# A change to a kernel

A Trainium2 kernel in Tile. Each change is traced through the code before it is run; then its result is given, and at the end why.

## The inputs

From the reference program:

~~~python
D_MODEL = 1024
BATCH = 1
SEQ = 1024
DEPTH = 1
GDN_HEADS = 4
GDN_HEAD_DIM = 128
GDN_WIDTH = GDN_HEADS * GDN_HEAD_DIM
GDN_CONV = 4
GDN_CHUNK = 64
DIL_HEADS = 8
DIL_HEAD_DIM = 64
DIL_WIDTH = DIL_HEADS * DIL_HEAD_DIM
DIL_PATTERNS = ((128, 1), (512, 4), (2048, 16))
BAND_BLOCK = 128
MIX_WIDTH = GDN_WIDTH + DIL_WIDTH
IN_COLS = 3 * GDN_WIDTH + GDN_WIDTH + 2 * GDN_HEADS + 3 * DIL_WIDTH
D_FF = 2816
FFN_CONV = 3
EPS = 1e-6
kernel_name = "hymba_gdn_dilated_convffn"
_drawn_inputs = setup_inputs
def setup_inputs(seed: int = 0) -> dict:
    key = jax.random.key(seed)
    ks = jax.random.split(key, 14)
    f32 = jnp.float32
    x = jax.random.normal(ks[0], (BATCH, SEQ, D_MODEL), f32)
    norm1_w = 1.0 + 0.02 * jax.random.normal(ks[1], (DEPTH, D_MODEL), f32)
    w_in = jax.random.normal(ks[2], (DEPTH, D_MODEL, IN_COLS), f32) * D_MODEL ** -0.5
    conv_qkv_w = jax.random.normal(ks[3], (DEPTH, GDN_CONV, 3 * GDN_WIDTH), f32) * GDN_CONV ** -0.5
    a_log = jnp.log(jax.random.uniform(ks[4], (DEPTH, GDN_HEADS), f32, 1.0, 16.0))
    dt = jnp.exp(jax.random.uniform(ks[5], (DEPTH, GDN_HEADS), f32, math.log(1e-3), math.log(1e-1)))
    dt_bias = dt + jnp.log(-jnp.expm1(-dt))
    gdn_norm_w = 1.0 + 0.02 * jax.random.normal(ks[6], (DEPTH, GDN_HEAD_DIM), f32)
    w_out = jax.random.normal(ks[7], (DEPTH, MIX_WIDTH, D_MODEL), f32) * MIX_WIDTH ** -0.5
    norm2_w = 1.0 + 0.02 * jax.random.normal(ks[8], (DEPTH, D_MODEL), f32)
    w_up = jax.random.normal(ks[9], (DEPTH, D_MODEL, 2 * D_FF), f32) * D_MODEL ** -0.5
    ffn_conv_w = jax.random.normal(ks[10], (DEPTH, FFN_CONV, 2 * D_FF), f32) * FFN_CONV ** -0.5
    w_down = jax.random.normal(ks[11], (DEPTH, D_FF, D_MODEL), f32) * D_FF ** -0.5
    final_norm_w = 1.0 + 0.02 * jax.random.normal(ks[12], (D_MODEL,), f32)
    return {"x": x, "norm1_w": norm1_w, "w_in": w_in, "conv_qkv_w": conv_qkv_w,
            "a_log": a_log, "dt_bias": dt_bias, "gdn_norm_w": gdn_norm_w, "w_out": w_out,
            "norm2_w": norm2_w, "w_up": w_up, "ffn_conv_w": ffn_conv_w, "w_down": w_down,
            "final_norm_w": final_norm_w}
def setup_inputs(seed=0):
    import zlib
    import numpy as np
    out = dict(_drawn_inputs(seed))
    spreads = {}
    factors = {'norm1_w': 3.633, 'gdn_norm_w': 6.476, 'norm2_w': 12.03, 'final_norm_w': 8.342}
    for name, (base, spread) in spreads.items():
        noise = np.random.default_rng([zlib.crc32(name.encode()), seed]).standard_normal(out[name].shape)
        drawn = base * np.exp(spread * noise) if base else spread * noise
        out[name] = __import__('jax').numpy.asarray(drawn.astype(out[name].dtype))
    for name, factor in factors.items():
        out[name] = (out[name] * factor).astype(out[name].dtype)
    return out
~~~

## The kernel

This version passes the check below. Parts that the changes do not touch are left out, as marked.

~~~python
import numpy as np
from contextlib import ExitStack
import concourse.bass as bass
import concourse.tile as tile
from concourse import mybir
F32 = mybir.dt.float32
F32R = mybir.dt.float32r
AF = mybir.ActivationFunctionType
OP = mybir.AluOpType
AX = mybir.AxisListType
PSUM = bass.MemoryType.PSUM
DRAM = bass.MemoryType.DRAM
P = 128
S = 1024
KT = 8
H = 4
NCH = 8
FT = 22
NEG = -1.0e30
APART = 0.5
EPS = 1e-6
SLOTS = {"kT": 2, "kU": 2, "dv": 2, "dw": 2, "kt": 4, "uy": 5, "qa": 4, "ev": 2, "go": 2, "Xa": 7, "Xb": 9}
TURNS = {"kT*": ("kT", "kU"), "dv*": ("dv", "dw"), "X": ("Xa",) * 7 + ("Xb",) * 9}
HTAGS = ("kU", "kU", "dw", "dw", "kt", "kt", "kt", "kt", "uy", "uy", "uy", "uy", "uy", "qa", "qa", "qa", "qa",
         "ev", "ev", "go", "go") + ("Xa",) * 7
R1TAGS = ("kU", "kt", "qa", "uy", "kt", "qa", "uy", "ev", "kU", "dw", "uy")
R2TAGS = ("kt", "kt", "uy", "uy", "qa", "qa", "ev", "go", "go", "dw", "Xa")
PTAGS = ("Xb",) * 9 + ("Xa",) * 2
TOKEN = "pe"
SLACK = 3.0
HOP = 0.5
ASLACK = 1.2
MSLACK = 1.5
PSLACK = 0.5
TSLACK = 0.8, 1.5
MGAP = 0.6
DENSE = ([("k", 3), ("a", 0, 0), ("a", 0, 1)] + [(c, h) for h in range(4) for c in "qv"] + [("a", 0, 2)]
         + [("a", p, i) for p in (1, 2, 3) for i in range(3)] + [("z", h) for h in range(4)])
class Weave:
    def __init__(self):
        self.pe = 0.0
        self.free = {}
        self.ready = {}
        self.made = {}
        self.used = {}
        self.rings = {}
        self.streams = []
        self.done = set()
    def add(self, level, gen):
        self.streams.append([self.pe, level, len(self.streams), gen])
    def slot(self, tile, tag, bufs):
        ring = self.rings.setdefault(tag, [])
        name = tile.tensor.name
        self.ready[name] = self.used.get(ring[-bufs], 0.0) if len(ring) >= bufs else 0.0
        ring.append(name)
        return tile
    def slot_free(self, tag, bufs):
        ring = self.rings.get(tag, [])
        return self.used.get(ring[-bufs], 0.0) - self.pe if len(ring) >= bufs else 0.0
    def account(self, engine, us, outs, ins, lag):
        names = [a.tensor.name for a in outs + ins]
        free = max(self.free.get(engine, 0.0), self.pe)
        t = max([free] + [d.get(n, 0.0) for n in names for d in (self.ready, self.made)]) + us
        self.free[engine] = free + us
        for n in names:
            self.used[n] = max(self.used.get(n, 0.0), t + lag)
        for a in outs:
            self.ready[a.tensor.name] = t + lag
    def product(self, us, out, *ins):
        names = [a.tensor.name for a in ins] + [out.tensor.name]
        self.pe = max([self.pe] + [self.ready.get(n, 0.0) for n in names]) + us
        for n in names:
            self.used[n] = max(self.used.get(n, 0.0), self.pe + 0.25)
        self.made[out.tensor.name] = self.pe + 0.25
    def need(self, *tiles, slack=0.0):
        return max([0.0] + [self.ready.get(t.tensor.name, 0.0) for t in tiles]) - self.pe + slack
    def until(self, name):
        while name not in self.done:
            yield 0.3
    def run(self):
        idle = 0
        while self.streams:
            ready = [s for s in self.streams if s[0] <= self.pe]
            if not ready:
                self.pe = min(s[0] for s in self.streams)
                idle += 1
# ... lines 87 to 96 left out
class Engine:
    def __init__(self, wv, eng, name, fixed, per, lag=0.28):
        self.args = wv, eng, name, fixed, per, lag
    def __getattr__(self, op):
        wv, eng, name, fixed, per, lag = self.args
        def call(*a, **kw):
            aps = [x for x in a + tuple(kw.values()) if hasattr(x, "tensor")]
            acc = [kw["accum_out"]] if "accum_out" in kw else []
            n = float(np.prod(aps[0].shape[1:]))
            us = 0.3 + 0.165 * n if kw.get("op") == OP.pow else fixed + per * n
            wv.account(name, us, aps[:1] + acc, aps[1:], lag)
            return getattr(eng, op)(*a, **kw)
        return call
def hybrid_layer(tc, I, out):
    nc = tc.nc
    wv = Weave()
    ve = Engine(wv, nc.vector, "vector", 0.07, 0.00105)
    ac = Engine(wv, nc.scalar, "scalar", 0.12, 0.00085)
    po_ = Engine(wv, nc.gpsimd, "gpsimd", 0.15, 0.0021)
    sy = Engine(wv, nc.sync, "sync", 0.05, 0.00142, 2.2)
    es = ExitStack()
    cp = es.enter_context(tc.tile_pool(name="cp", bufs=1))
    wp = es.enter_context(tc.tile_pool(name="wp", bufs=1))
    lp = es.enter_context(tc.tile_pool(name="lp", bufs=1))
    sp = es.enter_context(tc.tile_pool(name="sp", bufs=1))
    pp_ = es.enter_context(tc.tile_pool(name="pp", bufs=2, space=PSUM))
    dp = es.enter_context(tc.tile_pool(name="dp", bufs=1, space=DRAM))
    def tile_(pool, shape, dt, name, tag, bufs):
        return wv.slot(pool.tile(list(shape), dt, name=name, tag=tag, bufs=bufs), tag, bufs)
    turns = {}
    def A(name, tag, dt=F32, shape=(P, 1024)):
        if tag in TURNS:
            i = turns[tag] = turns.get(tag, -1) + 1
            tag = TURNS[tag][i % len(TURNS[tag])]
        return tile_(lp, shape, dt, name, tag, SLOTS[tag])
    def X(name, dt=F32R):
        return A(name, "X", dt)
    def const(name, shape, src=None):
        t = cp.tile(list(shape), F32, name=name)
        if src is not None:
            sy.dma_start(t, src)
        return t
    order = mybir.DependencyInfo(mybir.DependencyClass.NoSync, mybir.DependencyReason.DATA)
    def after(inst, anchor, reason="keeps a slot free until it is needed"):
        tc.add_manual_dep(inst.ins, anchor.ins.name, order, reason=reason)
    def mm(dst, lhs, rhs, us, start=True, stop=True, **kw):
        tc.stamp_issue_order_token(nc.tensor.matmul(dst, lhs, rhs, start=start, stop=stop, **kw).ins, TOKEN)
        wv.product(us, dst, lhs, rhs)
    def tp(dst, src):
        tc.stamp_issue_order_token(nc.tensor.transpose(dst, src, ident).ins, TOKEN)
        wv.product(0.11, dst, src)
    def mm3(dst, lhs, rhs, first, last, **kw):
        us = 0.2135 * rhs[0].shape[-1] / 512
        mm(dst, lhs[0], rhs[0], us, first, False, **kw)
        mm(dst, lhs[0], rhs[1], us, False, False, **kw)
        mm(dst, lhs[1], rhs[0], us, False, last, **kw)
    def split(src, hi, lo):
        ac.activation(hi, src, AF.Copy)
        return ve.tensor_tensor(lo, src, hi.bitcast(F32), op=OP.subtract)
    def weight(src, n=1024):
        st = tile_(wp, [P, n], F32, "wst", "wst", 2)
        sy.dma_start(st, src)
        hi = tile_(wp, [P, n], F32R, "whi", "whi", 2)
        lo = tile_(wp, [P, n], F32R, "wlo", "wlo", 2)
        split(st, hi, lo)
        return hi, lo
    def wk(src):
        return [t.rearrange("p (k m) -> p k m", k=KT) for t in weight(src)]
    n1 = const("n1", [P, KT], I["n1"])
    mhalf = const("mhalf", [P, NCH])
    ve.memset(mhalf, -0.5)
    phalf = const("phalf", [P, NCH])
    ve.memset(phalf, 0.5)
    def rsqrt(dst, src, n):
        po_.tensor_tensor(dst, src, mhalf[:, :n], op=OP.pow)
    mixer = dp.tile([8, P, S], F32, name="mixer")
    mdram = dp.tile([H, 32, 1024], F32, name="mdram")
    gdram = dp.tile([NCH * H, P], F32, name="gdram")
    xdram = dp.tile([H, 32, 1024], F32, name="xdram")
    xtdram = dp.tile([H, 32, 1024], F32, name="xtdram")
    apark = dp.tile([4, 3, P, S], F32, name="apark")
    qpark = dp.tile([H, P, S], F32, name="qpark")
    atpark = dp.tile([H, P, S], F32, name="atpark")
    xpark = dp.tile([KT, P, S], F32, name="xpark")
    upark = dp.tile([FT, P, S], F32, name="upark")
    def bank(tag, name="ps"):
        return tile_(pp_, (P, 512), F32, name, tag, 2)
    def next_bank(tag, *tiles, slack=0.0):
        while max(wv.need(*tiles), wv.slot_free(tag, 2)) + slack > 1e-3:
            yield max(wv.need(*tiles), wv.slot_free(tag, 2)) + slack
        return bank(tag)
    def half(i):
        return slice(i * 512, i * 512 + 512)
    def v8(t):
        return t.rearrange("p (c t) -> p c t", c=NCH)
# ... lines 192 to 196 left out
    def split_x(xt, k, sl):
        hi, lo = xs[k]
        ac.activation(hi[:, sl], xt[:, sl], AF.Copy, scale=n1[:, k:k + 1])
        ve.scalar_tensor_tensor(lo[:, sl], xt[:, sl], n1[:, k:k + 1], hi[:, sl].bitcast(F32), op0=OP.mult,
                                op1=OP.subtract)
    for k in range(KT):
# ... lines 203 to 205 left out
            wst = tile_(wp, [P, 2, 384], F32, "wst", "wst", 2)
# ... lines 207 to 245 left out
    gnw = const("gnw", [P, 1], I["gnw"])
    alog = const("alog", [P, H], bass.AP(tensor=I["a_log"].tensor, offset=I["a_log"].offset, ap=[[0, P], [1, H]]))
    dtb = const("dtb", [P, H], bass.AP(tensor=I["dt_bias"].tensor, offset=I["dt_bias"].offset, ap=[[0, P], [1, H]]))
    gw2 = const("gw2", [P, 1])
    ve.tensor_scalar(gw2, gnw, 0.5, None, op0=OP.mult)
    wba = tile_(sp, [P, KT, 32], F32, "wba", "t1", 1)
    po_.memset(wba, 0.0)
    sy.dma_start(wba[:, :, :8], I["wba"])
    ve.tensor_tensor(wba[:, :, :8], wba[:, :, :8], n1[:, :, None].to_broadcast([P, KT, 8]), op=OP.mult)
    barow = A("barow", "go")
    wbank = bank("atr", "warm")
    for _ in range(18):
        mm(wbank[:, :P], warm, warm, 0.3)
    pst = [bank(t) for t in ("hf", "asc", "ch") for _ in range(2)]
    def first():
        for k in range(KT):
            w = wk0[k // 2]
            for i in range(6) if k else (0, 2, 4, 1, 3, 5):
                yield wv.need(*xs[k], *w)
                m, h = divmod(i, 2)
                wm = [t[:, k % 2, m * P:(m + 1) * P] for t in w]
                mm3(pst[i], wm, [t[:, half(h)] for t in xs[k]], k == 0, k == KT - 1)
        wv.done.add("first")
    rst = const("rst", [P, NCH])
    rstdB = const("rstdB", [P, S])
    def norms():
        yield wv.need(acc, slack=8.0)
# ... lines 273 to 278 left out
        rsqrt(rst, rst, NCH)
        wv.done.add("rst")
        yield wv.need(rst)
        for h in range(2):
            pb = yield from next_bank("atr")
            for c in range(4):
                i = 4 * h + c
                tp(pb[:, c * P:(c + 1) * P], rst[:, i:i + 1].to_broadcast([P, P]))
            ve.tensor_copy(rstdB[:, half(h)], pb)
        wv.done.add("norms")
    beta = sp.tile([P, NCH, H], F32, name="beta")
    gc = sp.tile([P, NCH, H], F32, name="gc")
    ngam = sp.tile([P, NCH, H], F32, name="ngam")
    ngc = sp.tile([P, NCH, H], F32, name="ngc")
    def gates():
        yield wv.need(wba, xts[-1], slack=4.0)
        for h in range(2):
            pt = yield from next_bank("atr", wba, xts[-1])
            for k in range(KT):
                o = 32 * (k % 4)
                mm(pt[o:o + 32], wba[:, k, :], xts[k][:, half(h)], 0.23, k < 4, k >= 4, tile_position=(0, o))
                if k == 3:
                    yield APART
            ac.activation(barow[:, half(h)], pt, AF.Copy)
            yield APART
        yield wv.need(barow, slack=2.0)
        pt = yield from next_bank("atr", barow)
        for c in range(NCH):
            mm(pt[:, c * 8:(c + 1) * 8], barow[:, c * P:(c + 1) * P], sel, 0.215)
            if c % 2:
                yield APART
        yield from wv.until("rst")
        ba = sp.tile([P, NCH, 8], F32, name="ba")
        ve.tensor_tensor(ba, pt[:, :64].rearrange("p (c j) -> p c j", c=NCH),
                                rst[:, :, None].to_broadcast([P, NCH, 8]), op=OP.mult)
        ac.activation(beta, ba[:, :, :H], AF.Exp, scale=-1.0)
        ve.tensor_scalar(beta, beta, 1.0, None, op0=OP.add)
        ve.reciprocal(beta, beta)
        zt = sp.tile([P, NCH, H], F32, name="zt")
        ve.tensor_tensor(zt, ba[:, :, H:], dtb[:, None, :].to_broadcast([P, NCH, H]), op=OP.add)
        az = sp.tile([P, NCH, H], F32, name="az")
        ac.activation(az, zt, AF.Abs)
        ac.activation(az, az, AF.Exp, scale=-1.0)
        ac.activation(az, az, AF.Ln, bias=1.0)
        ve.scalar_tensor_tensor(az, zt, 0.0, az, op0=OP.max, op1=OP.add)
        ea = sp.tile([P, H], F32, name="ea")
        ac.activation(ea, alog, AF.Exp)
        g = sp.tile([P, NCH, H], F32, name="g")
        ve.scalar_tensor_tensor(g, az, -1.0, ea[:, None, :].to_broadcast([P, NCH, H]), op0=OP.mult,
                                       op1=OP.mult)
        pt = yield from next_bank("atr", g)
# ... lines 330 to 332 left out
        grow = tile_(sp, [NCH * H, P], F32, "grow", "osq", 1)
        ac.activation(grow, pt[:NCH * H, P:2 * P], AF.Copy)
        sy.dma_start(gdram, grow)
        ve.tensor_copy(gc, pt[:, :NCH * H].rearrange("p (c h) -> p c h", c=NCH))
        ve.tensor_scalar(ngc, gc, -1.0, None, op0=OP.mult)
        ac.activation(ngam, gc, AF.Exp)
        ve.tensor_scalar(ngam, ngam, -1.0, None, op0=OP.mult)
        wv.done.add("gates")
    def scaled(pair, name, by_class=False, tag="ev", t=None, hs=(0, 1)):
        if t is None:
            t = A(name, tag)
        for h in hs:
            sl = half(h)
            if by_class:
                ve.tensor_tensor(t[:, sl].rearrange("p (n c u) -> p n u c", n=4, c=4),
                                        pair[h].rearrange("p (n u c) -> p n u c", n=4, c=4),
                                        rstdB[:, sl].rearrange("p (n u c) -> p n u c", n=4, c=4), op=OP.mult)
            else:
                ve.tensor_tensor(t[:, sl], pair[h], rstdB[:, sl], op=OP.mult)
        return t
    klast = []
    kends = {}
    def conv_silu(pair, j, name, tag):
        xr = scaled(pair, "xr") if isinstance(pair, list) else pair
        y = A(name, tag)
        ac.activation(y, xr, AF.Copy, scale=gcw[:, j, 3:4])
        for d in (1, 2, 3):
            inst = ve.scalar_tensor_tensor(y[:, d:], xr[:, :S - d], gcw[:, j, 3 - d:4 - d], y[:, d:],
                                           op0=OP.mult, op1=OP.add)
            if j // 4 == 1 and d == 2 and klast:
                after(inst, klast[-1], "the keys before go first")
        if j // 4 != 1:
# ... lines 365 to 367 left out
        klast.append(ve.scalar_tensor_tensor(y, xr, 1.0, y, op0=OP.add, op1=OP.mult))
        kends[j - 4] = th, klast[-1]
        return y
    def silu2(pair, name):
        xr = scaled(pair, "xr")
        y = A(name, "ev")
        ac.activation(y, xr, AF.Tanh, scale=0.5)
        ve.scalar_tensor_tensor(y, y, 1.0, xr, op0=OP.add, op1=OP.mult)
        return y
    def small(name, bufs=2):
        return tile_(sp, (P, NCH), F32, name, name, bufs)
    G = [dict() for _ in range(H)]
    T = {}
    gated = {}
    def first_keys():
        xr = [scaled(pst[2 * h:2 * h + 2], "xr", tag=("ev", "ev", "qa")[h]) for h in range(3)]
        for h in range(3):
            T["k", h] = conv_silu(xr[h], 4 + h, "kT", "kT*")
            wv.add(3, kprep(h))
            yield wv.need(T["k", h])
    def dense():
        yield from wv.until("first")
        yield from wv.until("norms")
        wv.add(2, first_keys())
        nxt = None
        for i, col in enumerate(DENSE):
            kind, h = col[:2]
            if kind == "z":
                yield from wv.until(("o", h))
            w = nxt or wk(I["wi"][i])
            if i + 1 < len(DENSE):
# ... lines 399 to 429 left out
        for hh in range(2):
# ... lines 431 to 447 left out
        kT = T["k", h]
# ... lines 449 to 468 left out
        yield wv.need(kT, slack=SLACK)
# ... lines 470 to 478 left out
        ve.tensor_tensor(ke, bp, eg, op=OP.mult)
# ... lines 480 to 493 left out
        d.update(kT=kT, dec=dec, ge=ge, nk=nk, bp=bp, ke=ke, um=um)
# ... lines 495 to 497 left out
    def qprep(h, qT):
        d = G[h]
        yield from wv.until(("k", h))
        yield wv.need(qT, slack=SLACK)
# ... lines 502 to 506 left out
        at = A("at", "qa", shape=(P, NCH, P))
# ... lines 508 to 520 left out
        d.update(rq=rq, gq=gq)
        wv.done.add(("q", h))
    def vprep(h, vT):
        yield from wv.until(("q", h))
        yield wv.need(vT, slack=SLACK)
        G[h]["vtok"] = yield from tokens(vT, A("vtok", ("dv", "dw")[h % 2]), G[h]["nk"])
        wv.done.add(("v", h))
    def forward_sub():
        mt_t = A("mt", "go")
# ... lines 530 to 549 left out
    def apart():
        while wv.pe < mlast[0] + MGAP:
            yield mlast[0] + MGAP - wv.pe
    def merge(pair, anchor):
        tag = ("asc", "ch")[pair]
        yield wv.need(xdram)
        hs2 = (2 * pair, 2 * pair + 1)
# ... lines 557 to 568 left out
        halves = [(slice(64 * p, 64 * p + 32), slice(64 * p + 32, 64 * p + 64)) for p in range(2)]
        w1p = bank(tag)
        yield wv.need(w1p, x64, *yts, slack=18.0)
        w1v = w1p.rearrange("p (h c j) -> p h c j", h=2, c=NCH)
# ... lines 573 to 579 left out
        for b, op in ((halves[0][1], True), (halves[1][1], False)):
            if op:
                ac.activation(w1[b], w1v[b], AF.Copy)
            else:
                ve.tensor_copy(w1[b], w1v[b])
        y1p = bank(tag)
        yield wv.need(y1p, w1, slack=MSLACK)
        y1v = y1p.rearrange("p (h c j) -> p h c j", h=2, c=NCH)
# ... lines 588 to 595 left out
        for a, b in halves:
            for e in range(2):
                ac.activation(yts[e][a, :, b], y1v[a, e], AF.Copy, scale=-1.0)
        ve.tensor_scalar(x64[32:64, :, :, 0:32], y1v[32:64], -1.0, None, op0=OP.mult)
        lo, up = slice(0, 64), slice(64, 128)
        w2p = [bank(tag) for _ in range(2)]
        yield wv.need(*w2p, x64, *yts, slack=MSLACK)
        w2 = []
        for e in range(2):
# ... lines 605 to 610 left out
            if e == 0:
                ac.activation(w2[e][up], w2v[up], AF.Copy)
            else:
                ve.tensor_copy(w2[e][up], w2v[up])
        for e in range(2):
            y2p = bank(tag)
            yield wv.need(y2p, w2[e], slack=MSLACK)
            yield from apart()
# ... lines 619 to 622 left out
            if e == 0:
                ac.activation(yts[e][lo, :, up], y2v[lo], AF.Copy, scale=-1.0)
            else:
                ve.tensor_scalar(yts[e][lo, :, up], y2v[lo], -1.0, None, op0=OP.mult)
            G[hs2[e]]["yt"] = yts[e]
            wv.done.add(("m", hs2[e]))
    def chain_load(h, s):
        t = A("qat", "go" if s == 1 and h < 2 else "qa", shape=(P, 2, 512))
        sy.dma_start(t[:, 0, :], qpark[h][:, half(s)])
        sy.dma_start(t[:, 1, :], atpark[h][:, half(s)])
        return t
    ct = []
    def chain(h):
        for i in range(H):
            yield from wv.until(("m", i))
            yield from wv.until(("v", i))
        d = G[h]
        kT, ktok, vtok, yt, ge, rq, gq, ke = [d[n] for n in ("kT", "ktok", "vtok", "yt", "ge", "rq", "gq", "ke")]
        if not ct:
            ct.append(A("ct", "uy", shape=(P, 8, P)))
        sts = ct[0][:, 2 * h:2 * h + 2, :]
        qa = chain_load(h, 0)
        ps = bank(("asc", "ch")[h // 2])
        ms = small("ms", 4)
        tg = str(h)
        st = None
        for c in range(NCH):
            cs = slice(c * P, (c + 1) * P)
            if c == 2 and h < 2:
                qb = chain_load(h, 1)
            if c == 3 and h >= 2:
                yield from wv.until(("c", h - 2, 3))
                qb = chain_load(h, 1)
            if c == 4:
# ... lines 657 to 669 left out
            if c < NCH - 1:
                wke = tile_(sp, [P, P], F32, "wke", "r" + tg, 1)
                ve.tensor_scalar(wke, ps[:, P:2 * P], ke[:, c:c + 1], None, op0=OP.mult)
            ac.activation(w, ps[:, P:2 * P], AF.Copy)
            if c < NCH - 1:
                yield wv.need(wke, slack=HOP)
# ... lines 676 to 685 left out
            mm(po[:, :P], at, w, 0.215)
            ac.activation(vtok[:, cs], po[:, :P], AF.Copy, scale=rq[:, c:c + 1])
            if c:
                ve.scalar_tensor_tensor(vtok[:, cs], po[:, P:2 * P], gq[:, c:c + 1], vtok[:, cs], op0=OP.mult,
# ... lines 690 to 693 left out
            ac.activation(osq, vtok[:, cs], AF.Square, accum_out=ms[:, c:c + 1])
            wv.done.add(("c", h, c))
        ve.tensor_scalar(ms, ms, 1.0 / 128, EPS, op0=OP.mult, op1=OP.add)
        rsqrt(ms, ms, NCH)
        po_.tensor_tensor(v8(vtok), v8(vtok), ms[:, :, None].to_broadcast([P, NCH, P]), op=OP.mult)
        wv.add(1, finish(h, vtok))
    def finish(h, osb):
        for hh in range(2):
            pt = yield from next_bank("atr", osb)
            for c in range(4):
                i = 4 * hh + c
                tp(pt[:, c * P:(c + 1) * P], osb[:, i * P:(i + 1) * P])
            ot = tile_(sp, [P, 512], F32, "ot", "t2", 2)
            ac.activation(ot, pt, AF.Copy, scale=gw2)
            sy.dma_start(mixer[h][:, half(hh)], ot)
        wv.done.add(("o", h))
    def by_block(t):
        return t.rearrange("p (n c u) -> p n c u", n=NCH, c=4)
    def att_load(pi):
        qT, kT, vT = [A(nm, "uy") for nm in ("qT", "kT", "vT")]
        for i, t in ((2, vT), (0, qT), (1, kT)):
            sy.dma_start(t, apark[pi, i])
        return qT, kT, vT
    def att_values(vT):
        vn, vc = A("vn", "kt"), A("vc", "kt")
        for hh in range(2):
            pt = yield from next_bank("atr", vT, slack=ASLACK * (hh == 0))
            for c in range(4):
                i = 4 * hh + c
                tp(pt[:, c * P:(c + 1) * P], vT[:, i * P:(i + 1) * P])
            ac.activation(vn[:, half(hh)], pt, AF.Copy)
        for c in range(4):
            for n in range(4):
                sy.dma_start(vc[32 * n:32 * n + 32].rearrange("u (c b d) -> u c b d", c=4, b=2)[:, c],
                             vn[32 * c:32 * c + 32].rearrange("u (b n d) -> u n b d", b=2, n=4)[:, n])
        wv.ready[vc.tensor.name] = max(wv.pe, wv.ready[vn.tensor.name]) + 6.0
        return vn, vc
    HALVES = (slice(0, 64), slice(64, 128))
    def attention():
        for h in range(H):
            yield from wv.until(("o", h))
        mks = [A("mk", "go") for _ in range(2)]
        sy.dma_start(mks[0], I["mk"][0])
        sy.dma_start(mks[1], I["mk"][1])
        yield from wv.until(("a", 0, 2))
        qkv = att_load(0)
        cur = qkv[:2] + (yield from att_values(qkv[2]))
        def mask(n):
            i, o, step, w, m = {0: (0, 128, 352, 128, 2), 1: (1, 0, 128, 128, 3), 2: (1, 384, 128, 128, 3),
                                3: (0, 608, 128, 128, 3)}.get(n, (0, 0, 480 - 32 * n, 256, 2))
            t = mks[i]
            return bass.AP(tensor=t.tensor, offset=t.offset + o, ap=[t.ap[0], [step, m], [1, w]]), m
        def scores(pair):
            for it, tag in zip(pair, ("asc", "atr")):
                it["k0"] = max(it["n"] - 1, 0) * P
                it["n1"] = (it["n"] + 1) * P - it["k0"]
                it["wd"] = it["n1"] + P * it["nb"]
                it["ps"] = [bank(tag) for _ in range(2)]
            yield wv.need(*pair[0]["ps"], *pair[1]["ps"], pair[0]["q"], pair[0]["k"])
            for it in pair:
                n, k0, n1_ = it["n"], it["k0"], it["n1"]
                for e, er in enumerate(HALVES):
                    mm(it["ps"][e][:, :n1_], it["q"][er, n * P:(n + 1) * P], it["k"][er, k0:k0 + n1_], 0.00085 * n1_)
            for it in pair:
                n, n1_, wd = it["n"], it["n1"], it["wd"]
                for c in range(4):
                    o = slice(32 * c, 32 * c + 32)
                    for e, er in enumerate(HALVES):
                        mm(it["ps"][e][o, n1_:wd].rearrange("p (n u) -> p n u", u=32),
                           it["q"][er, n * P + 32 * c:n * P + 32 * c + 32], by_block(it["k"])[er, :4 * it["nb"], c, :],
                           0.00022 * (wd - n1_), tile_position=(64 * e, 32 * c))
                softmax(it)
        def softmax(it):
            pss, wd = it.pop("ps"), it["wd"]
            sm = it["sm"] = A("sm", "dv*", shape=(P, 2, 512))
            mx = tile_(sp, [P, 4], F32, "mx", "mx", 4)
            mn, den = mx[:, :2], mx[:, 2:]
            mv, m = mask(it["n"])
            for e in range(2):
                ve.tensor_tensor_reduce(out=sm[:, e, :wd].rearrange("p (a b) -> p a b", a=m),
                                        in0=pss[e][:, :wd].rearrange("p (a b) -> p a b", a=m), in1=mv, scale=-0.125,
                                        scalar=-NEG, op0=OP.add, op1=OP.min, accum_out=mn[:, e:e + 1])
            for e in range(2):
                ac.activation(sm[:, e, :wd], sm[:, e, :wd], AF.Exp, bias=mn[:, e:e + 1], scale=-1.0,
                              accum_out=den[:, e:e + 1])
            ve.reciprocal(den, den)
            for e in range(2):
                ve.tensor_scalar(sm[:, e, :wd], sm[:, e, :wd], den[:, e:e + 1], None, op0=OP.mult)
        def turn(pair):
            pts = A("pt", "dv*", shape=(P, 4, 256))
            for b, (it, tag) in enumerate(zip(pair, ("asc", "atr"))):
                sm, wd, n1_ = it["sm"], it["wd"], it["n1"]
                it["pt"] = []
                for e in range(2):
                    pt = pts[:, 2 * b + e, :]
                    it["pt"].append(pt)
                    pp = bank(tag)
                    yield wv.need(pp, sm, slack=TSLACK[b])
                    for i in range(wd // P):
                        tp(pp[:, i * P:(i + 1) * P], sm[:, e, i * P:(i + 1) * P])
                    ve.tensor_copy(pt[:, :n1_], pp[:, :n1_])
                    ac.activation(it["pb"][e][:, it["u"]].rearrange("p b t -> p (b t)"), pp[:, n1_:wd], AF.Copy)
        def values(pair):
            yield wv.need(pair[0]["po"], *pair[0]["pt"], slack=-PSLACK)
            for it in pair:
                u = it["u"]
                for i in range(it["n1"] // P):
                    for e, er in enumerate(HALVES):
                        mm(it["po"][er, u * P:(u + 1) * P], v8(it["vn"])[:, it["k0"] // P + i, er],
                           it["pt"][e][:, i * P:(i + 1) * P], 0.11, u == 0 and i == 0, False, skip_group_check=True)
        def merge_classes(g):
            vcv = g["vc"].rearrange("p (c b d) -> p c b d", c=4, b=2)
            po, nb = g["po"], g["nb"]
            yield wv.need(*g["pb"], slack=-PSLACK)
            for c in range(4):
                for b in range(nb):
                    for e in range(2):
                        er = slice(64 * e, 64 * e + 64)
                        mm(po[er].rearrange("p (u t) -> p u t", u=4)[:, :, 32 * c:32 * c + 32],
                           vcv[:, c, b, er], g["pb"][e][:, :, b, 32 * c:32 * c + 32], 0.14,
                           False, c == 3 and b == nb - 1, skip_group_check=True)
        def give(g):
            po, hh = g["po"], g["hh"]
            oT = tile_(sp, [P, 512], F32, "oT", "t2", 2)
            ve.tensor_copy(oT.rearrange("p (n u c) -> p n c u", n=4, c=4),
                           po.rearrange("p (n c u) -> p n c u", n=4, c=4))
            if g["pi"] < 3 or hh == 0:
                sy.dma_start(mixer[4 + g["pi"]][:, half(hh)], oT)
            else:
                last["oT"] = oT
            if hh == 1:
                wv.done.add(("o", 4 + g["pi"]))
        pipe = []
        def advance(pair):
            done = pipe.pop() if pipe else None
            if done is not None:
                yield from turn(done)
            if pair is not None:
                yield from scores(pair)
                pipe.append(pair)
            if done is not None:
                yield from values(done)
                if done[1]["u"] == 3:
                    yield from merge_classes(done[0]["g"])
                    give(done[0]["g"])
        for pi in range(4):
            q, k, vn, vc = cur
            for hh in range(2):
                nb = 1 + hh
                if hh == 1 and pi < 3:
                    yield from wv.until(("a", pi + 1, 2))
                    qkv = att_load(pi + 1)
                po = bank("ch")
                pb = [A("pb", "qa", shape=(P, 4, nb, P)) for _ in range(2)]
                if pi == 3 and hh == 1:
                    wv.done.add("last group")
                g = dict(po=po, pb=pb, nb=nb, hh=hh, pi=pi, vc=vc)
                for u in (0, 2):
                    yield from advance([dict(n=4 * hh + i, u=i, q=q, k=k, vn=vn, nb=nb, po=po, pb=pb, g=g)
                                        for i in (u, u + 1)])
            if pi < 3:
                cur = qkv[:2] + (yield from att_values(qkv[2]))
        yield from advance(None)
    ots = {}
    last = {}
    x1 = {}
    MORDER = (0, 4, 1, 5, 2, 6, 3, 7)
    def load_residual(m):
        x1[m] = A("x1", "kT")
        sy.dma_start(x1[m], I["xT"][m * P:(m + 1) * P, :])
    def mixer_splits():
        yield from wv.until("dense")
        load_residual(MORDER[0])
        load_residual(MORDER[1])
        wv.done.add("residual")
        for i in range(8):
            yield from wv.until(("o", i))
            ots[i] = (X("ohi"), X("olo"))
            if i < H:
                split(gated[i], *ots[i])
            else:
                src = A("ot", "ev")
                for h in range(2):
                    sl = half(h)
                    if i < 7 or h == 0:
                        sy.dma_start(src[:, sl], mixer[i][:, sl])
                    split(src[:, sl] if i < 7 or h == 0 else last["oT"], *[t[:, sl] for t in ots[i]])
            yield wv.need(*ots[i])
            wv.done.add(("ot", i))
    fcw = tile_(sp, (P, 2 * FT, 3), F32, "fcw", "fcw", 1)
    sy.dma_start(fcw, I["fcw"])
    n2 = const("n2", [P, KT], I["n2"])
    fw = const("fw", [P, KT], I["fw"])
    def out_proj():
        yield from wv.until("dense")
        ws = [wk(I["wo"][m]) for m in MORDER[:2]]
        yield from wv.until("last group")
        yield from wv.until("residual")
        pts = {m: [bank(t) for _ in range(2)] for m, t in zip(MORDER, ("hf", "ch"))}
        for k, j in [(k, j) for j in range(2) for k in range(7)] + [(7, 0), (7, 1)]:
            yield from wv.until(("ot", k))
            m, w = MORDER[j], ws[j]
            for h in range(2):
                yield wv.need(pts[m][h], *w, *ots[k])
                mm3(pts[m][h], [t[:, k, :] for t in w], [t[:, half(h)] for t in ots[k]], k == 0, k == 7)
        for j, m in enumerate(MORDER):
            w = ws.pop(0)
            for h in range(2):
                if j > 1:
                    pt = bank("hf")
                    yield wv.need(pt, *w)
                    for k in range(8):
                        mm3(pt, [t[:, k, :] for t in w], [t[:, half(h)] for t in ots[k]], k == 0, k == 7)
                        yield 0.0
                else:
                    pt = pts[m][h]
                ve.tensor_tensor(x1[m][:, half(h)], x1[m][:, half(h)], pt, op=OP.add)
            if j + 2 < 8:
                ws.append(wk(I["wo"][MORDER[j + 2]]))
                load_residual(MORDER[j + 2])
            elif j == 6:
                up_first()
                wv.done.add("last weights")
            residual(m)
        wv.done.add("proj")
    hb = {}
    B = {n: [None] * 4 for n in ("B11", "B21", "B22", "T1", "T2", "T3", "T4")}
    hcount = [0]
    def block(name, tag):
        t = A(name, tag, F32R, (P, 2, 512))
        return t[:, 0, :], t[:, 1, :]
    def hblock(name, i):
        b = B[name][i] = block(name, HTAGS[hcount[0]])
        hcount[0] += 1
        return b
    def split_block(b, src):
        ac.activation(b[0], src, AF.Copy)
        ve.tensor_tensor(b[1], src, b[0].bitcast(F32), op=OP.subtract)
    def residual(m):
        sy.dma_start(xpark[m], x1[m])
        t = hb[m] = A("hb", "dv")
        for h in range(2):
            ac.activation(t[:, half(h)], x1[m][:, half(h)], AF.Copy, scale=n2[:, m:m + 1])
        i = m % 4
        if m < 4:
# ... lines 939 to 958 left out
    def rms2_power():
        ps = bank("atr")
        for c in range(NCH):
            mm(ps[:, c:c + 1], rstdB[:, c * P:(c + 1) * P], ones[:, :1], 0.215)
        rs = sp.tile([P, NCH], F32, name="rs")
        ve.tensor_scalar(rs, ps[:, :NCH], 1.0 / 1024, EPS, op0=OP.mult, op1=OP.add)
        rsqrt(rs, rs, NCH)
        return rs
    def rms2_spread(rs):
        for h in range(2):
            pb = bank("atr")
            for c in range(4):
                tp(pb[:, c * P:(c + 1) * P], rs[:, 4 * h + c:4 * h + c + 1].to_broadcast([P, P]))
            ve.tensor_copy(rstdB[:, half(h)], pb)
    W = {}
    raws = {}
    def load_up(n):
        raws[n] = []
        for gu in range(2):
            t = tile_(wp, [P, 1024], F32, "wst", "wst" if gu == 0 or n == 0 else "whi", 2)
            sy.dma_start(t, I["wu"][n, gu])
            raws[n].append(t)
# ... lines 981 to 1007 left out
    def up_first():
        load_up(0)
        up_weights(0, ("A11", "S1"))
    PRODUCTS = {"P1": ("A11", "B11"), "P2": ("A12", "B21"), "P3": ("S4", "B22"), "P4": ("A22", "T4"),
                "P5": ("S1", "T1"), "P6": ("S2", "T2"), "P7": ("S3", "T3")}
    def up_product(n, name, pt, first=True, last=True, ks=range(4)):
        wn, hn = PRODUCTS[name]
        w = W[n][wn]
        for k in ks:
            yield wv.need(pt, w[0], w[1], *B[hn][k][:2])
            mm3(pt, [t[:, k * P:(k + 1) * P] for t in w[:2]], B[hn][k][:2], first and k == 0, last and k == 3,
                skip_group_check=True)
    def up(n, before):
        xg, xu = A("xg", "kT"), A("xu", "kT")
        pa = bank("asc", "pa")
        yield from up_product(n, "P1", pa, True, False)
        p1 = tile_(sp, [P, 512], F32, "p1", "t2", 2)
        ac.activation(p1, pa, AF.Copy)
        if before is not None:
            yield from before()
        pc = bank("ch", "pc")
        if before is None:
            yield from up_product(n, "P5", pc, True, False)
            pd = bank("hf", "pd")
            yield from up_product(n, "P2", pd, ks=range(3))
        yield from up_product(n, "P6", pa, False, False)
        u2 = tile_(wp, [P, 512], F32, "u2", "wlo", 2)
        ac.activation(u2, pa, AF.Copy)
        if before is None:
            yield from up_product(n, "P2", pd, False, ks=(3,))
            rs = rms2_power()
        else:
            yield from up_product(n, "P5", pc, True, False)
        yield from up_product(n, "P7", pa, False, False)
        if before is None:
            rms2_spread(rs)
        else:
            pd = yield from next_bank("hf")
            yield from up_product(n, "P2", pd)
        u3 = tile_(sp, [P, 512], F32, "u3", "t2", 2)
        ac.activation(u3, pa, AF.Copy)
        ve.tensor_tensor(xu[:, half(1)], u3, pc, op=OP.add)
        ve.tensor_tensor(xg[:, half(0)], p1, pd, op=OP.add)
        yield from up_product(n, "P4", pa, False, True)
        ac.activation(xu[:, half(0)], pa, AF.Copy)
        def rest():
            yield from up_product(n, "P3", pc, False)
            ve.tensor_tensor(xg[:, half(1)], u2, pc, op=OP.add)
            del W[n]
            up_tail(n, xg, xu)
        ve.tensor_tensor(xu, xu, rstdB, op=OP.mult)
        last["rest"] = rest
    def up_tail(n, xg, xu):
        ys = []
        for gu, xr in ((1, xu), (0, xg)):
# ... lines 1063 to 1065 left out
            y = A("y", "dv")
            ac.activation(y, xr, AF.Copy, scale=fcw[:, j, 2:3])
            for d in (1, 2):
                ve.scalar_tensor_tensor(y[:, d:], xr[:, :S - d], fcw[:, j, 2 - d:3 - d], y[:, d:],
# ... lines 1070 to 1073 left out
        ve.tensor_tensor(yg, yg, yu, op=OP.mult)
        sy.dma_start(upark[n], yg)
    UORDER = ("A11", "S1", "S2", "S3", "A12", "S4", "A22")
    def mlp_up():
        yield from wv.until("last weights")
        yield from wv.until("proj")
        up_weights(0, ("A12", "S2", "A22", "S3", "S4"))
        rest = None
        for n in range(FT):
            if n + 1 < FT:
                load_up(n + 1)
            yield from up(n, rest)
            rest = last["rest"]
            if n + 1 < FT:
                up_weights(n + 1, UORDER)
        prep(0, 0)
        yield from rest()
        wv.done.add("up")
    HT = FT // 2
    R1, R2 = {}, {}
# ... lines 1094 to 1096 left out
    LAST = 5
    def raw_tile(name, tag, src, n=2):
        t = tile_(wp, [P, n, 512], F32, name, tag, 2)
        sy.dma_start(t, src)
        return t
    def wd_rows(j, mg):
        v = I["wd"].rearrange("(e j p) c -> j p e c", e=2, p=P)
        return v[j, :, :, mg * 512:mg * 512 + 512]
    def acts(name, tag, j, hh):
        t = A(name, tag, shape=(P, 2, 512))
        sy.dma_start(t, upark.rearrange("(e j) p t -> j p e t", e=2)[j, :, :, half(hh)])
        return t
    def split_pair(src):
        hi, lo = [], []
        for d in (hi, lo):
            d.append(A("pr", PTAGS[pcount[0] % len(PTAGS)], F32R, (P, 2, 512)))
            pcount[0] += 1
        split_block((hi[0], lo[0]), src)
        return [(hi[0][:, i, :], lo[0][:, i, :]) for i in range(2)]
    def split_one(src, tag=None):
        if tag is None:
            tag = PTAGS[pcount[0] % len(PTAGS)]
            pcount[0] += 1
        t = A("pr", tag, F32R, (P, 2, 512))
        b = t[:, 0, :], t[:, 1, :]
        split_block(b, src)
        return b
    def prep(stage, j):
        if stage == 0:
            g = raw_tile("wd", ("wst", "whi")[j % 2], wd_rows(j, 0))
            r = R1[j] = acts("r1", R1TAGS[j], j, 0)
            ops[stage, j] = list(zip(split_pair(g), split_pair(r)))
            q = R2[j] = A("r2", R2TAGS[j], shape=(P, 2, 512))
            sy.dma_start(q[:, 0, :], upark[j][:, half(1)])
            ve.tensor_tensor(r[:, 0, :], q[:, 0, :], r[:, 0, :], op=OP.subtract)
        elif stage == 1:
            u = raw_tile("wd", "wst", wd_rows(j, 1))
            a = raw_tile("wa", "whi", wd_rows(j, 0)[:, 0:1], 1)
            r, q = R1[j], R2[j]
# ... lines 1136 to 1143 left out
        elif stage == 2:
            g = raw_tile("wd", "wst", wd_rows(j, 0))
            u = raw_tile("wd", "whi", wd_rows(j, 1))
            ve.tensor_tensor(g, g, u, op=OP.subtract)
            ve.tensor_tensor(g[:, 1, :], g[:, 0, :], g[:, 1, :], op=OP.add)
            r = R2[j]
            ve.tensor_tensor(r[:, 0, :], r[:, 1, :], r[:, 0, :], op=OP.subtract)
            ops[stage, j] = list(zip(split_pair(g), split_pair(r)))
        else:
            a = raw_tile("wa", ("wst", "whi")[j % 2], wd_rows(j, 1)[:, 1:2], 1)
            ops[stage, j] = [(split_one(a[:, 0, :]), split_one(R1[j][:, 1, :], R2TAGS[j]))]
    def load_x1(mg, hh):
        for m in range(4 * mg, 4 * mg + 4):
            if not hh:
                x1h[m] = A("x1h", ("kT", "kT", "dv", "dv", "Xa", "Xa", "Xa", "Xa")[m])
            sy.dma_start(x1h[m][:, half(hh)], xpark[m][:, half(hh)])
    def down(pd, i, op, sl, first, last_):
        (whi, wlo), (hhi, hlo) = op
        c = slice(i * P, (i + 1) * P)
        mm3(pd[:, sl], (whi[:, c], wlo[:, c]), (hhi[:, sl], hlo[:, sl]), first, last_, skip_group_check=True)
    def part(m, hh, sl):
        return slice(512 * hh + sl.start, 512 * hh + sl.stop)
    def add_to(pd, m, hh, sl):
        x = x1h[m][:, part(m, hh, sl)]
        ve.tensor_tensor(x, x, pd[:, sl], op=OP.add)
    def complete(m, hh, sl):
        sp_ = part(m, hh, sl)
        x = x1h[m][:, sp_]
        sq = tile_(sp, [P, 512], F32, "sq3", "t2", 2)
        ac.activation(sq[:, sl] if m else rstdB[:, sp_], x, AF.Square)
        if m:
            ve.tensor_tensor(rstdB[:, sp_], rstdB[:, sp_], sq[:, sl], op=OP.add)
    def final_norm(hh, sl, tags, between=None):
# ... lines 1177 to 1186 left out
        pb = bank(tags[1])
# ... lines 1188 to 1193 left out
    STEPS = [(s_, j) for s_ in range(4) for j in range(HT)]
    XLOADS = {6: (0, 0), 12: (1, 0), 14: (0, 1), 16: (1, 1)}
    ADDS = (((0, 0), (0, 0)), ((0, 1), (1, 1)), ((1, 1), (0, 1)))
# ... lines 1197 to 1200 left out
        pb = [bank(t, "dw") for t in ("hf", "ch") for _ in range(2)]
# ... lines 1202 to 1225 left out
        def last_product(i, sl):
            for j in range(HT - LAST, HT):
                down(pa[i], i, ops[3, j][0], sl, False, j == HT - 1)
            add_to(pa[i], 4 + i, 0, sl)
            complete(4 + i, 0, sl)
# ... lines 1231 to 1256 left out
    def tile_of(c):
        return w[:, c:c + 128].reshape(8, 128, 128).transpose(1, 0, 2).reshape(128, 1024)
# ... lines 1259 to 1293 left out
def kernel(**inputs):
    import concourse.bacc as bacc
    from concourse.bass_utils import run_bass_kernel_spmd
    arrays = host_inputs(inputs)
    nc = bacc.Bacc("TRN2", target_bir_lowering=False, num_devices=1)
    I = {n: nc.dram_tensor(f"in_{n}", a.shape, mybir.dt.from_np(a.dtype), kind="ExternalInput").ap()
         for n, a in arrays.items()}
    out = nc.dram_tensor("out_xT", (1024, S), F32, kind="ExternalOutput").ap()
    with tile.TileContext(nc, schedule_with_timeline_sim=True) as tc:
        hybrid_layer(tc, I, out)
    r = run_bass_kernel_spmd(nc, [{f"in_{n}": a for n, a in arrays.items()}], core_ids=[0])
    return np.ascontiguousarray(r.results[0]["out_xT"].T).reshape(1, S, 1024)
~~~

## The check

Each version is built for the chip and then run in the instruction-level simulator with its race detector on. The run must end, and the outputs must be finite and agree with the reference within bounds. A version can fail by a data race, a semaphore race, a deadlock, NaN or inf, wrong values, a read of memory that it has not written, or a refusal by the build. The simulator fills memory that was never written with NaN and refuses most reads of bytes that still belong to an earlier tile. Tile gives a tile its slot at its first write; tiles of one tag take their slots in the order in which the code first writes them, while other ready work may be reordered; a deadlock over slots is found when the kernel is built. The race detector takes semaphore waits and drains, with what follows from them, as order. Queue order serves between TensorE's matmuls and transposes, except in the row-tile case below; on another engine it does not order a compute instruction's write after an earlier compute instruction's read, whatever the distance. It also counts as data races, when nothing orders them, two engines on one PSUM bank and 32-partition quadrant, reads included; two matmuls from different row tiles of one tiling mode into one bank and quadrant; and two Pool instructions in which different Q7 cores both read or both write the same 16 partitions, the cores being counted from each operand's start partition. A wait on an engine's compute instruction covers its earlier compute instructions. Most reads of SBUF or PSUM bytes last written under another tensor's name are refused, padding included.

## Change 1, to the kernel above

~~~diff
--- before.py
+++ after.py
@@ -32,7 +32,8 @@
 ASLACK = 1.2
 MSLACK = 1.5
 PSLACK = 0.5
-TSLACK = 0.8, 1.5
+TSLACK = 1.0, 0.2
+URGENT = 400
 MGAP = 0.6
 DENSE = ([("k", 3), ("a", 0, 0), ("a", 0, 1)] + [(c, h) for h in range(4) for c in "qv"] + [("a", 0, 2)]
          + [("a", p, i) for p in (1, 2, 3) for i in range(3)] + [("z", h) for h in range(4)])
@@ -139,6 +140,11 @@
     order = mybir.DependencyInfo(mybir.DependencyClass.NoSync, mybir.DependencyReason.DATA)
     def after(inst, anchor, reason="keeps a slot free until it is needed"):
         tc.add_manual_dep(inst.ins, anchor.ins.name, order, reason=reason)
+    def urgent(f):
+        def g(*a):
+            with tc.high_priority(offset=URGENT):
+                return f(*a)
+        return g
     def mm(dst, lhs, rhs, us, start=True, stop=True, **kw):
         tc.stamp_issue_order_token(nc.tensor.matmul(dst, lhs, rhs, start=start, stop=stop, **kw).ins, TOKEN)
         wv.product(us, dst, lhs, rhs)
@@ -763,6 +769,7 @@
                            it["q"][er, n * P + 32 * c:n * P + 32 * c + 32], by_block(it["k"])[er, :4 * it["nb"], c, :],
                            0.00022 * (wd - n1_), tile_position=(64 * e, 32 * c))
                 softmax(it)
+        @urgent
         def softmax(it):
             pss, wd = it.pop("ps"), it["wd"]
             sm = it["sm"] = A("sm", "dv*", shape=(P, 2, 512))
@@ -779,6 +786,11 @@
             ve.reciprocal(den, den)
             for e in range(2):
                 ve.tensor_scalar(sm[:, e, :wd], sm[:, e, :wd], den[:, e:e + 1], None, op0=OP.mult)
+        @urgent
+        def turned(it, e, pt, pp):
+            wd, n1_ = it["wd"], it["n1"]
+            ve.tensor_copy(pt[:, :n1_], pp[:, :n1_])
+            ac.activation(it["pb"][e][:, it["u"]].rearrange("p b t -> p (b t)"), pp[:, n1_:wd], AF.Copy)
         def turn(pair):
             pts = A("pt", "dv*", shape=(P, 4, 256))
             for b, (it, tag) in enumerate(zip(pair, ("asc", "atr"))):
@@ -791,8 +803,7 @@
                     yield wv.need(pp, sm, slack=TSLACK[b])
                     for i in range(wd // P):
                         tp(pp[:, i * P:(i + 1) * P], sm[:, e, i * P:(i + 1) * P])
-                    ve.tensor_copy(pt[:, :n1_], pp[:, :n1_])
-                    ac.activation(it["pb"][e][:, it["u"]].rearrange("p b t -> p (b t)"), pp[:, n1_:wd], AF.Copy)
+                    turned(it, e, pt, pp)
         def values(pair):
             yield wv.need(pair[0]["po"], *pair[0]["pt"], slack=-PSLACK)
             for it in pair:
@@ -812,6 +823,7 @@
                         mm(po[er].rearrange("p (u t) -> p u t", u=4)[:, :, 32 * c:32 * c + 32],
                            vcv[:, c, b, er], g["pb"][e][:, :, b, 32 * c:32 * c + 32], 0.14,
                            False, c == 3 and b == nb - 1, skip_group_check=True)
+        @urgent
         def give(g):
             po, hh = g["po"], g["hh"]
             oT = tile_(sp, [P, 512], F32, "oT", "t2", 2)
@@ -824,10 +836,12 @@
             if hh == 1:
                 wv.done.add(("o", 4 + g["pi"]))
         pipe = []
-        def advance(pair):
+        def advance(pair, more=None):
             done = pipe.pop() if pipe else None
             if done is not None:
                 yield from turn(done)
+            if more is not None:
+                last["values"] = yield from more
             if pair is not None:
                 yield from scores(pair)
                 pipe.append(pair)
@@ -849,10 +863,11 @@
                     wv.done.add("last group")
                 g = dict(po=po, pb=pb, nb=nb, hh=hh, pi=pi, vc=vc)
                 for u in (0, 2):
+                    more = att_values(qkv[2]) if (hh, u) == (1, 2) and pi < 3 else None
                     yield from advance([dict(n=4 * hh + i, u=i, q=q, k=k, vn=vn, nb=nb, po=po, pb=pb, g=g)
-                                        for i in (u, u + 1)])
+                                        for i in (u, u + 1)], more)
             if pi < 3:
-                cur = qkv[:2] + (yield from att_values(qkv[2]))
+                cur = qkv[:2] + last["values"]
         yield from advance(None)
     ots = {}
     last = {}
@@ -890,12 +905,12 @@
         yield from wv.until("last group")
         yield from wv.until("residual")
         pts = {m: [bank(t) for _ in range(2)] for m, t in zip(MORDER, ("hf", "ch"))}
-        for k, j in [(k, j) for j in range(2) for k in range(7)] + [(7, 0), (7, 1)]:
+        for k in range(8):
             yield from wv.until(("ot", k))
-            m, w = MORDER[j], ws[j]
-            for h in range(2):
-                yield wv.need(pts[m][h], *w, *ots[k])
-                mm3(pts[m][h], [t[:, k, :] for t in w], [t[:, half(h)] for t in ots[k]], k == 0, k == 7)
+            for m, w in zip(MORDER, ws):
+                for h in range(2):
+                    yield wv.need(pts[m][h], *w, *ots[k])
+                    mm3(pts[m][h], [t[:, k, :] for t in w], [t[:, half(h)] for t in ots[k]], k == 0, k == 7)
         for j, m in enumerate(MORDER):
             w = ws.pop(0)
             for h in range(2):
~~~

### Trace

1. Hunks in order.
- `TSLACK = 1.0, 0.2`, `URGENT = 400`: constants for waiting estimates and a scheduling offset.
- `urgent(f)`: runs a plain function under `tc.high_priority(offset=URGENT)`.
- `@urgent` on `softmax`: tiles `sm` (tags dv/dw), `mx`, banks asc/atr.
- New `turned`: the two evacuations from `turn`, into `pts` and `pb`, from banks asc/atr.
- `@urgent` on `give`: `oT` (tag t2), a `ch` bank, the mixer DMA.
- `advance(pair, more=None)`: runs `more` between `turn(done)` and `scores(pair)`, stores `last["values"]`.
- Attention loop: `att_values(qkv[2])` moves into the advance of hh=1, u=2; `cur` uses `last["values"]`. Touches tags uy, kt and bank tag atr.
- `out_proj`: the order of the first two output tiles' products changes from one tile after the other to alternating per k. Touches bank tags hf and ch.

2. `urgent` and generators. A decorated generator would leave the `with` before its body ran. `softmax`, `turned` and `give` contain no `yield`, so each body runs within the context. `scores` calls `softmax` only at run time, after the name is bound. `turned` receives `it`, `e`, `pt`, `pp`; its `it["pb"]`, `it["u"]`, `it["n1"]`, `it["wd"]` are fields the pair dictionaries hold or `scores` sets. The operands are those of the two removed lines: PSUM read by Vector and Scalar into SBUF, which the Trainium skill's PSUM page allows. Both read one bank; Tile's bank tracking orders them.

3. Could priority make a later tile of a tag overtake an earlier one's slot? In attention the dv/dw order is `sm`, `sm`, then per advance `pts`, `sm`, `sm`. First writes are the reduce in `softmax` and the copy in `turned`, both urgent, and first writes of one tag keep code order. For `oT`, tag t2, earlier `ot` tiles are written in `finish`, before `("o", h)` lets attention start. Priority does not remove data dependencies either, so this part closes.

4. Early `att_values`. At pi=0, hh=1 `qkv = att_load(1)` runs before the u loop, so `qkv[2]` exists at u=2. At pi=3 `more` is None, and `cur` is not reassigned.
The kt slots number 4. Writes: vn0, vc0, vn1, vc1, then at pi=1 vn2 needs vn0's slot. The last reads of vn0 and vc0 are `values` and `merge_classes` of pair (0,1,u=2), emitted in the advance of (1,0,u=0). The early call for vn2 is in the advance of (1,1,u=2), three advances later. For vn3 at pi=2 the last reads of vn1 were emitted in (2,0,0).

5. The uy slots number 5. During load 1, q0 and k0 live and vT0 is finished with, leaving three for vT1, qT1, kT1. The same count holds for load 2 and load 3. Moving the reader of vT earlier only frees its slot earlier.

6. Bank atr within that advance: `turn` allocates two banks for the second item and evacuates each before the next; `att_values` takes two and evacuates each into `vn`; `scores` then takes two. Each reused bank has its readers emitted earlier. `last["values"]` has a key of its own, and the pair is read into `cur` in the same trip. These lines close the attention part.

7. `out_proj`, banks. It waits `wv.until("last group")`, then executes `pts = {m: [bank(t) for _ in range(2)] for m, t in zip(MORDER, ("hf", "ch"))}`: m=0 on hf, m=4 on ch, two banks each. Tag ch has 2 slots. Attention's `po = bank("ch")` uses the same tag.
`wv.done.add("last group")` comes directly after po(3,1) is created, before its first advance. At that point:
- po(2,1) was given away in the advance of (3,0,0), so its slot is free or soon free.
- po(3,0) was written by `values` of pair (3,0,u=0), and still needs `values` of (3,0,u=2), `merge_classes` and `give`, all in the coming advance.
- po(3,1) is unwritten and has no slot yet.

8. New order of products after that point: k=0: pts[0][0] (hf), pts[0][1] (hf), pts[4][0] (ch), pts[4][1] (ch); then k=1. So the third `mm3` takes a ch slot and the fourth the other. Formerly `for k, j in [(k, j) for j in range(2) for k in range(7)]` put 14 hf products first, at 3 × 0.2135 µs each about 9 µs.

9. Does the wait `yield wv.need(pts[m][h], *w, *ots[k])` hold back the ch writes? `slot` computes ready once, at creation, from `self.used.get(ring[-bufs], 0.0)`. For pts[4][0], ring[-2] is po(3,0), whose recorded use is only the past `values` of u=0. For pts[4][1], ring[-2] is po(3,1), with no use, giving 0.0. So the estimate says ready at once, though neither `give` has been emitted.

10. Is there time for four products? In the advance of (3,1,0), `turn` yields until `sm` of the second pair of (3,0) is ready plus 1.0. By the printed rates a 512-wide reduce or scale costs about 0.6 µs on Vector and an exp about 0.55 on Scalar, with 0.28 lag per step: roughly 3 to 4 µs after the scores, minus about 0.9 µs of `values` between. A product is 0.64 µs, so three or four fit in this gap, and two further `turn`s follow before `give` of (3,1). Reaching pts[4][1] before that last `give` takes only four products in all.
They need `ots[0]`, weights and "dense". Those depend on when dense ends; the `run` choice and the stream levels are left out, so the exact weave cannot be fixed.

11. Consequence of such emission. TensorE order is stamped by `tc.stamp_issue_order_token(..., TOKEN)`. If pts[4][1] is written before `give(3,0)` is emitted, its matmul waits for po(3,0) to be released, which needs `values` and `merge_classes` matmuls stamped behind it: a cycle. If it falls later but before `give(3,1)`, it waits on po(3,1), whose remaining matmuls stand behind it, or po(3,1) itself finds no slot. The latter cannot be freed either: pts[4] is evacuated only after k=7, which needs `("ot", 7)`, for which `last["oT"]` comes from `give(3,1)`. Tile finds this at build.

12. Values: each pts bank still sees k=0 with start and k=7 with stop, alone in its bank, so accumulation is unharmed by alternation. `ws` still holds two weights; hi/lo have two slots each. Nothing else there fails.

13. Weighing. The attention changes close on slots and readers. The reordered `out_proj` takes both ch banks from its fourth product, while the last attention group still needs ch. It escapes only if dense ends so late that out_proj gets fewer than four products in before the final `give`. The forecast is a slot deadlock reported at build.

Verdict before the run: it deadlocks (chance of passing: 32 in 100).

### Result

The version deadlocked.

~~~text
DeadlockException: Deadlock detected!
Tile x1_5354 (needed by I-5355, InstDMACopy from kernel.py::109) is waiting for a slot of tag 'kT' of pool 'lp' (bufs=2); all of that tag's slots are held by x1_4988, x1_4990.
Tile whi_5350 (needed by I-5352, InstActivation from kernel.py::109) is waiting for a slot of tag 'whi' (without tag= or offset=, a tile's tag is its name) of pool 'wp' (bufs=2); all of that tag's slots are held by whi_4998, whi_5004.
Tile wst_5462 (needed by I-5463, InstDMACopy from kernel.py::109) is waiting for a slot of tag 'wst' (without tag= or offset=, a tile's tag is its name) of pool 'wp' (bufs=2); all of that tag's slots are held by wst_5348, wst_5374.
Tile ps_4916 (needed by I-5176, InstMatmult from kernel.py::149) is waiting for a slot of tag 'ch' of pool 'pp' (bufs=2); all of that tag's slots are held by ps_5010, ps_5011.
If the tiles on a line above must be live at the same time, raise bufs= for their tag or give some of them another tag.
  line 1317, in kernel: with tile.TileContext(nc, schedule_with_timeline_sim=True) as tc:
~~~

## Trying a fix

Step 11 found this in its last case: ps_4916, wanted by matmul I-5176, fits po(3,1), and ps_5010 and ps_5011 fit pts[4]. The kT, whi and wst lines follow. The ch products must wait for ("o", 7); the k-outer loop would then stall hf too, so hf goes first.

~~~diff
--- before.py
+++ after.py
@@ -906,10 +906,12 @@
         yield from wv.until("residual")
         pts = {m: [bank(t) for _ in range(2)] for m, t in zip(MORDER, ("hf", "ch"))}
-        for k in range(8):
+        for k, j in [(k, j) for j in range(2) for k in range(7)] + [(7, 0), (7, 1)]:
             yield from wv.until(("ot", k))
-            for m, w in zip(MORDER, ws):
-                for h in range(2):
-                    yield wv.need(pts[m][h], *w, *ots[k])
-                    mm3(pts[m][h], [t[:, k, :] for t in w], [t[:, half(h)] for t in ots[k]], k == 0, k == 7)
+            if j:
+                yield from wv.until(("o", 7))
+            m, w = MORDER[j], ws[j]
+            for h in range(2):
+                yield wv.need(pts[m][h], *w, *ots[k])
+                mm3(pts[m][h], [t[:, k, :] for t in w], [t[:, half(h)] for t in ots[k]], k == 0, k == 7)
         for j, m in enumerate(MORDER):
             w = ws.pop(0)
~~~

The flag ("o", 7) is set in the last `give`, so every matmul and the evacuation of po(3,1) come before the first write of pts[4]; both ch slots can then be released. The attention never waits for `out_proj`, so the new wait adds no cycle. Each bank still starts at k=0 and stops at k=7. The remaining risk is a second fault of the urgent priorities or the earlier `att_values`, hidden until now; the message shows no sign of one. Chance of passing: 87 in 100.

The patched version passed the check.

The pass confirms that keeping the `ch` products behind the last `give` removes the deadlock, and the kept attention hunks pass with it. It does not separate the wait from the restored order, and the patched version was not run on a chip. The patch cures the fault for the check but gives up the alternation of the two output tiles before k=7, so the `out_proj` hunk is largely taken back.

## Why change 1 failed

The deciding rule comes from the check's terms: a tile holds one of its tag's two slots from its first write, not from `bank("ch")`. So the two `ch` tiles of `out_proj` could go ahead of the last group's `po`, although that was created first. Before the change, 14 products on `hf` came first, about 9 µs at 0.64 µs each. Timing protected these lines, not a dependency.

On a chip. The build stops while the instructions are being ordered, so no program exists and nothing reaches a chip.

The trace in hindsight. Steps 8 and 11 decided it: the fourth product takes the second `ch` slot, and `("ot", 7)` closes the cycle.

Step 10 is false at "512-wide": the second pair of the first half has n=2 and 3 with nb=1, so `wd` is 256 + 128 = 384, giving about 0.47 µs on Vector and 0.45 on Scalar. Its "about 0.9 µs of `values`" is false too: the pair (3,0,u=0) has n=0 and 1, so one block and two blocks for each of two halves, six products at 0.11, about 0.66 µs. Its "roughly 3 to 4 µs" is too low as well: in `account` each operation of `softmax` on one item waits for the one before and its 0.28 lag, so two reduces, two exps, the reciprocal and two scales at these widths add up to about 4.8 µs, before the slack of 1.0. More than "three or four" products fit in that gap.

Of step 11's alternatives the message settles "po(3,1) itself finds no slot"; since `pts` holds both slots, the earlier group had released its own. Step 10's weave rested on a guess, as `run` and `dense` are partly left out; the message shows that four products came early enough. The patched version replaces that dependence on timing by the wait for `("o", 7)`.

To carry over. When a change makes a stream write tiles of a shared tag earlier, check that these tiles leave a slot for every tile of that tag on which their own release depends, and that no write that waits for a slot stands, in its engine's order, ahead of the work that frees the slot. A waiting estimate such as `wv.need` does not reserve a slot.
